# A change to a kernel

A Trainium2 kernel in raw Bass. Each change is traced through the code before it is run; then its result is given, and at the end why.

## The inputs

From the reference program:

~~~python
D_MODEL = 1024
BATCH = 1
SEQ = 512
DEPTH = 2
DEC_BATCH = 8
DEC_SEQ = 8
PAST_LEN = 4096
PAGE_SIZE = 128
POOL_WINDOWS = (2, 4, 8, 16)
POOL_GROUPS = 4
POOL_GW = D_MODEL // 16
POOL_W = POOL_GROUPS * POOL_GW
POOL_KEEP = max(POOL_WINDOWS) - 1
MLA_HEADS = 8
QK_NOPE = D_MODEL // 16
QK_ROPE = D_MODEL // 32
V_HEAD = D_MODEL // 16
Q_LORA = 3 * D_MODEL // 8
KV_LORA = D_MODEL // 4
ROPE_THETA = 10000.0
MLA_SCALE = (QK_NOPE + QK_ROPE) ** -0.5
Q_BLOCK = 128
GM_CHUNK = 128
GM_GROUPS = 4
GM_GC = D_MODEL // 16
GM_W = GM_GROUPS * GM_GC
D_FF = ((8 * D_MODEL // 3 + 255) // 256) * 256
CONV_W = 3
N_GATES = 3
IN_SIZES = (POOL_W, Q_LORA, KV_LORA, QK_ROPE, GM_W, GM_W, N_GATES * D_MODEL)
IN_COLS = sum(IN_SIZES)
IN_SPLITS = tuple(int(v) for v in np.cumsum(IN_SIZES)[:-1])
ALPHA = (2.0 * DEPTH) ** 0.25
BETA = (8.0 * DEPTH) ** -0.25
RMS_EPS = 1e-6
LN_EPS = 1e-5
kernel_name = "hybrid_pool_mla_gmlp_deepnorm_step"
~~~

The reference program's inputs, by name, type and shape:

~~~text
x_prompt: float32 [1, 512, 1024]
x_sample: float32 [8, 8, 1024]
cache_ckv: float32 [2, 320, 128, 256]
cache_kpe: float32 [2, 320, 128, 32]
state_pool: float32 [2, 8, 15, 256]
state_ffn: float32 [2, 8, 2, 5632]
page_table: int32 [8, 32]
w_in: float32 [2, 1024, 4512]
pool_w: float32 [2, 4, 64, 64]
pool_scale: float32 [2, 256]
w_pool_out: float32 [2, 256, 1024]
q_norm_g: float32 [2, 384]
w_uq: float32 [2, 384, 768]
kv_norm_g: float32 [2, 256]
w_uk: float32 [2, 256, 8, 64]
w_uv: float32 [2, 256, 8, 64]
w_mla_out: float32 [2, 512, 1024]
v_norm_g: float32 [2, 256]
v_norm_b: float32 [2, 256]
w_spatial: float32 [2, 4, 128, 128]
b_spatial: float32 [2, 4, 128]
w_gmlp_out: float32 [2, 256, 1024]
w_out: float32 [2, 1024, 1024]
ln1_g: float32 [2, 1024]
ln1_b: float32 [2, 1024]
w_up: float32 [2, 1024, 5632]
conv_w: float32 [2, 3, 5632]
conv_b: float32 [2, 5632]
w_down: float32 [2, 2816, 1024]
ln2_g: float32 [2, 1024]
ln2_b: float32 [2, 1024]
~~~

## The kernel

This version passes the check below. Parts that the changes do not touch are left out, as marked.

~~~python
from contextlib import ExitStack
import concourse.bass as bass
from concourse import mybir
F32 = mybir.dt.float32
F32R = mybir.dt.float32r
I32 = mybir.dt.int32
ALU = mybir.AluOpType
ACT = mybir.ActivationFunctionType
AX = mybir.AxisListType
P = 128
D = 1024
DT = D // P
SEQ = 512
DB, DS = 8, 8
NS = DB * DS
T = SEQ + NS
HT = T // 2
DEPTH = 2
PAGES = 32
WINDOWS = (2, 4, 8, 16)
KEEP = max(WINDOWS) - 1
HEADS, NOPE, ROPE, VH = 8, 64, 32, 64
QL, KL = 384, 256
QT, KT = QL // P, KL // P
FF = 2816
FT = FF // P
FH = FT // 2
SCALE = float((NOPE + ROPE) ** -0.5)
ALPHA = float((2.0 * DEPTH) ** 0.25)
RMS_EPS, LN_EPS = 1e-6, 1e-5
NEG = -1.0e30
KR0 = 256 + QL + KL
UV0 = KR0 + ROPE
GATE0 = UV0 + 512
EXTP = KEEP + SEQ
EXTS = KEEP + DS
# ... lines 37 to 49 stand in the diff
UW = FH * P
WSTEP = 128
IN_FIRST = (0, 1, 2, 3, 4, 10)
UP_FIRST = (0, 2, 4)
U_INA, U_IN, U_UQ, U_MIX, U_OUT, U_UPA = 0, 6, 18, 20, 52, 68
# ... lines 55 to 78 left out
BRANCH_W = B_BD + 4 * NS
N_MEET = 2
CONST_COLS = [("ident", 128), ("rot", 128), ("cos", T), ("sin", T), ("triu", 128), ("cmask", 128),
              ("two_i", 64), ("bmask", 64), ("ones", 128), ("sel", 512), ("swap", 128),
              ("ramp", 32), ("invw", 2), ("maskn", 256), ("pmod", 1)]
# ... lines 84 to 90 stand in the diff
        top = [0]
        def region(nbytes):
            base = top[0]
            top[0] += (nbytes + 31) // 32 * 32
            return base
        r_x = region(DT * TB)
        r_xs = region(2 * DT * TB)
        r_m = region(2 * FH * TB)
        r_y = region(4 * TB)
        r_z = region(11 * TB)
        r_q = region(18432)
# ... lines 102 to 108 stand in the diff
            return nc.alloc_sbuf_tensor_at("m_" + name, shape, dt, offset=base + offset, align_bytes=4)
        X = at("X", [P, DT, T], F32, r_x)
        XH = at("XH", [P, DT, T], F32R, r_xs)
        XL = at("XL", [P, DT, T], F32R, r_xs + DT * TB)
        LSQ = at("LSQ", [P, DT, T], F32, r_xs + DT * TB)
        Z = at("Z", [P, 10, T], F32, r_z)
        CQH = at("CQH", [P, QT, T], F32R, r_xs)
        CQL = at("CQL", [P, QT, T], F32R, r_xs + 3 * TB)
        QR = at("QR", [P, 2, T], F32, r_xs + 6 * TB)
        ROT = at("ROT", [P, 3, T], F32, r_xs + 8 * TB)
# ... lines 119 to 124 left out
        CKS = at("CKS", [P, KT, NS], F32, o); o += KT * NS * 4
        VN = at("VN", [NS, KL], F32, o); o += KL * 4
        CKH = at("CKH", [P, KT, T], F32R, o); o += KT * TB
        CKL = at("CKL", [P, KT, T], F32R, o); o += KT * TB
        assert o <= r_m + 17 * TB
        OAC = at("OAC", [P, DB, KL], F32, r_m + 17 * TB)
# ... lines 131 to 141 left out
        assert o <= r_m + 2 * FH * TB
        SQV = at("SQV", [P, 2, T], F32, o); o += 2 * TB
        assert o <= r_m + 2 * FH * TB
        DD = at("DD", [P, 2, T], F32, r_t)
        YA = at("YA", [P, 2, T], F32, r_y)
        YC = at("YC", [P, 2, T], F32, r_y + 2 * TB)
        YL = at("YL", [P, 4, T], F32R, r_y)
        OLS = at("OLS", [P, KT, 512], F32, r_q)
        WUKT = at("WUKT", [P, 4, KL], F32, r_q + 4096)
# ... lines 151 to 161 stand in the diff
        PRB = at("PRB", [P, 512], F32, r_t)
        o = r_t + 2048
        NMX = at("NMX", [P, DB, 5], F32, o); o += DB * 5 * 4
        SU = at("SU", [P, DB, 4], F32, o); o += DB * 16
        AL = at("AL", [P, DB, 4], F32, o); o += DB * 16
# ... lines 167 to 173 left out
        o = r_xs
# ... lines 175 to 177 left out
        WUKH = at("WUKH", [P, KT, 512], F32R, r_xs)
        WUKL = at("WUKL", [P, KT, 512], F32R, r_xs + 4096)
        WUVH = at("WUVH", [P, KT, 512], F32R, r_xs + 8192)
        WUVL = at("WUVL", [P, KT, 512], F32R, r_xs + 12288)
        assert o <= r_xs + 2 * DT * TB
        KNH = at("KNH", [P, 4, SEQ], F32R, r_z)
        KNL = at("KNL", [P, 4, SEQ], F32R, r_z + 8192)
        WUK2 = at("WUK2", [P, KT, 512], F32, r_q + 4096)
# ... lines 186 to 188 left out
        YBH = at("YBH", [P, 4, T], F32R, r_z)
        YBL = at("YBL", [P, 4, T], F32R, r_z + 4 * TB)
        SIG = at("SIG", [P, 3, T], F32, r_z + 8 * TB)
# ... lines 192 to 199 left out
        SFT = at("SFT", [P, 2 * FT, 16], F32, r_z + 22528)
        o = r_z
# ... lines 202 to 206 left out
        assert o <= r_z + 22528
# ... lines 208 to 210 left out
        WS = [at(f"WS{n}", [P, UW if n in (0, 1, 5, 6) else D], F32, o) for n, o in
              enumerate((r_w, r_w + UW * 4, r_m + 16 * TB, r_m + 16 * TB + D * 4, r_t, r_q + 3 * TB, r_q + 3 * TB + UW * 4))]
        WH = [at(f"WH{n}", [P, D if n in (2, 3) else UW], F32R, o) for n, o in
              enumerate((r_w + 2 * UW * 4, r_w + 3 * UW * 4, r_y, r_q + 8192, r_z, r_z + 2 * UW * 4))]
        WL = [at(f"WL{n}", [P, D if n in (2, 3) else UW], F32R, o) for n, o in
              enumerate((r_w + 4 * UW * 4, r_w + 5 * UW * 4, r_y + D * 4, r_q + 8192 + D * 4,
                         r_z + UW * 4, r_z + 3 * UW * 4))]
        CST = at("CST", [P, CONST_W], F32, r_c)
        PARS = at("PARS", [P, DEPTH * NPAR], F32, r_p)
        IDXS = at("IDXS", [P, 2, DB * NG], I32, r_i)
        PTB = at("PTB", [P, DB * PAGES], I32, r_z + 3 * TB)
        PTF = at("PTF", [P, 2, DB * NG], F32, r_z + 3 * TB + 1024)
# ... lines 223 to 227 left out
        col, C = 0, {}
        for name, n in CONST_COLS:
            C[name] = CST[:, col:col + n]
# ... lines 231 to 233 left out
        PS = ctx.enter_context(nc.psum_tensor("PS", [P, 8, 512], F32))
# ... lines 235 to 240 left out
        S = {}
        for names in (
# ... lines 243 to 253 left out
                "g_landed0 g_landed1 g_landed2 g_landed3 qs_turned",
                "in_mm in_max in_exp in_turned in_pt in_pv in_set even_mm kt_mm kt_act kt_dve s_mm s_max s_exp p_turned "
# ... lines 256 to 259 left out
                "sf_in e_prefix0 e_prefix1 e_free0 e_free1 c_ready silu h_ready h_hi h_lo",
        ):
            for name in names.split():
                S[name] = ctx.enter_context(nc.semaphore("s_" + name))
        def past(e):
# ... lines 265 to 270 stand in the diff
            e.drain().then_inc(S[mine], 1)
            for other in ("met_pe", "met_act", "met_dve"):
                e.wait_ge(S[other], l * N_MEET + k + 1)
            past(e)
        def half_of(half):
            return slice(half * HT, (half + 1) * HT)
        def param(l, c):
            return PARS[:, l * NPAR + c:l * NPAR + c + 1]
        def ln(n, half, k=DT):
# ... lines 280 to 284 left out
        def pair(par, rows=slice(0, P)):
            return PS[rows, 2 * par:2 * par + 2, 0:HT]
# ... lines 287 to 294 left out
        def _(sp):
# ... lines 296 to 311 left out
            for c in range(4):
                k = slice(2 * c, 2 * c + 2)
                sp.dma_start(X[:, k, 0:HT], x_t[:, k, 0:HT]).then_inc(S[f"x_in{c}"], 16)
            for l in range(DEPTH):
# ... lines 316 to 329 left out
                sp.wait_ge(S["pv_mm"], CREDIT["pv_mm"] + (l + 1) * NU2)
# ... lines 331 to 353 left out
        def _(pool):
            for name, n in CREDIT.items():
                pool.sem_inc(S[name], n)
            def norm(l, n, m0):
                def sum_up(half, k):
# ... lines 359 to 363 left out
                    pool.tensor_tensor(XS[:, h], X[:, 0, h] if k == 1 else XS[:, h], X[:, k, h], ALU.add)
# ... lines 365 to 367 left out
                def sum_squares(half, k):
                    pool.wait_ge(S["n_sq"], ln(n, half, k + 1))
                    h = half_of(half)
                    pool.tensor_tensor(SS[:, h], LSQ[:, 0, h] if k == 1 else SS[:, h], LSQ[:, k, h], ALU.add)
# ... lines 372 to 374 left out
                def add_bias(half, k):
                    pool.wait_ge(S["n_lo"], ln(n + 1, half, k + 1))
                    h = half_of(half)
                    pool.tensor_scalar(X[:, k, h], X[:, k, h], param(l, (C_1B, C_2B)[n % 2] + k), None, ALU.add)\
# ... lines 379 to 392 left out
            for l in range(DEPTH):
                pool.wait_ge(S["yc"], l + 1)
                past(pool)
                for u in range(NU2):
                    b, j = u // 4, u % 4
                    if u == 1:
                        for other in ("met_pe", "met_act", "met_dve"):
                            pool.wait_ge(S[other], l * N_MEET + 1)
                    if u == 3:
                        pool.wait_ge(S["s_mm"], l * NU2 + 1)
# ... lines 403 to 416 stand in the diff
        @block.scalar
        def _(act):
            def copy(out, in_):
                return nc.scalar.activation(out, in_, ACT.Copy)
# ... lines 421 to 431 left out
            act.dma_start(PTB[:, :], page_table.rearrange("b n -> (b n)").partition_broadcast(P))\
# ... lines 433 to 506 left out
            for l in range(DEPTH):
# ... lines 508 to 598 left out
                act.dma_start(o_kpe[bass.ds(l, 1)].rearrange("o r t -> (o r) t"), Z[0:ROPE, 5, :])\
# ... lines 600 to 610 left out
                copy(CKH[:, :, :], Z[:, 3:5, :]).then_inc(S["ck_hi"], 1)
                act.wait_ge(S["vn_mm"], l + 1)
                copy(VN[:, :], PS[0:NS, 1, 0:256])
                act.wait_ge(S["qs_mm"], l + 1)
                for ct in range(KT):
# ... lines 616 to 624 stand in the diff
                for t in range(4):
                    nc.scalar.activation(PRB[:, t * NS:(t + 1) * NS], PS[:, 7, t * NS:(t + 1) * NS], ACT.Exp,
                                         bias=MXI[:, t:t + 1], scale=-1.0,
                                         accum_out=SUI[:, t:t + 1]).then_inc(S["in_exp"], 1)
                act.wait_ge(S["in_turned"], l + 1)
                copy(PT[0:NS, :, :], PS[0:NS, 6, :].rearrange("p (t q) -> p t q", t=4)).then_inc(S["in_pt"], 1)
                def keys(u):
                    for half in range(2):
                        act.wait_ge(S["kt_mm"], l * NU2 + u + 2 * half + 1)
                        copy(KT2[:, half, 0, :], PS[:, 2 + 2 * half, :]).then_inc(S["kt_act"], 1)
                def probs(u):
                    act.wait_ge(S["p_turned"], l * NU2 + u + 1)
                    act.wait_ge(S["pv_mm"], CREDIT["pv_mm"] + l * NU2 + u)
                    if u == 0:
                        act.wait_ge(S["in_pv"], l + 1)
                    copy(PT[:, :, :], PS[:, 6, :].rearrange("p (j q) -> p j q", j=4)).then_inc(S["pt_ev"], 1)
# ... lines 641 to 650 stand in the diff
                for u in range(NU2):
                    if u % 4 == 0:
                        keys(u)
                    if u >= 1:
                        probs(u - 1)
                    exponentials(u)
                    if u == NU2 - 2:
                        act.wait_ge(S["wuk2_in"], (l + 1) * 16)
                        act.wait_ge(S["pv_mm"], CREDIT["pv_mm"] + l * NU2 + NU2 - 2)
                        copy(WUKH[:, :, :], WUK2[:, :, :]).then_inc(S["pre_hi"], 1)
                    if u == NU2 - 1:
# ... lines 662 to 670 left out
                probs(NU2 - 1)
# ... lines 672 to 674 left out
                copy(IDR[:, :], C["ident"])
                for z in (0, 2):
                    nc.scalar.activation(CM3[:, z * P:(z + 1) * P], C["ident"], ACT.Copy, scale=0.0)
                copy(CM3[:, P:2 * P], C["cmask"]).then_inc(S["pre_hi"], 1)
# ... lines 679 to 681 left out
                nc.scalar.activation(CEX[:, :, :], CDF[:, :, :], ACT.Exp).then_inc(S["cex"], 1)
# ... lines 683 to 687 left out
                def exponentials(u):
                    n = (u % 4 + 1) * P
                    act.wait_ge(S["a_max"], l * 16 + u + 1)
                    for e in range(2):
                        slot = 2 * (u % 2) + e
                        act.wait_ge(S["a_turned"], CREDIT["a_turned"] + l * 32 + 2 * u + e - 3)
                        nc.scalar.activation(PP[:, slot, 0:n], PS[:, slot, 0:n], ACT.Exp,
# ... lines 695 to 793 left out
        def _(pe):
# ... lines 795 to 871 left out
            ident = C["ident"]
            for l in range(DEPTH):
# ... lines 874 to 933 left out
                def turn_rope(u):
# ... lines 935 to 939 left out
                    for h in range(2):
                        mm = pe.matmul(PS[:, 6 + h, 0:HT], C["rot"], QR[:, u, h * HT:(h + 1) * HT], start=True, stop=True)
# ... lines 942 to 956 left out
                for i in range(4):
                    for ct in range(KT):
                        for e in range(2):
                            half = slice(64 * e, 64 * e + 64)
                            at0 = (ct * 4 + i) * NS
                            mm = pe.matmul(PS[:, 4 + e, at0:at0 + NS], WUKT[half, i, ct * P:(ct + 1) * P], QS[half, i, :],
# ... lines 963 to 966 left out
                for ct in range(KT):
                    mm = pe.transpose(PS[0:NS, 1, ct * P:(ct + 1) * P], Z[:, 3 + ct, SEQ:T], ident)
                mm.then_inc(S["vn_mm"], 1)
                for u in range(2):
                    pe.wait_ge(S["qpe"], l * 2 + u + 1)
                    for r in range(4):
                        h = 4 * u + r
                        mm = pe.matmul(PS[:, 0, h * NS:(h + 1) * NS], C["sel"][:, r * P:(r + 1) * P], QPE[:, u, SEQ:T],
# ... lines 975 to 977 left out
                for t in range(4):
                    out, q = PS[:, 7, t * NS:(t + 1) * NS], slice(t * P, (t + 1) * P)
                    for ct in range(KT):
                        pe.matmul(out, QSF[:, ct, q], CKS[:, ct, :], start=(ct == 0), stop=False)
                    mm = pe.matmul(out, QSP[0:ROPE, q], KPF[0:ROPE, SEQ:T], start=False, stop=True)
# ... lines 983 to 1033 stand in the diff
                    pe.wait_ge(S["kt_dve"], (l * NU2 + u) // 2 + 2)
                    nope_scores(u, 1).then_inc(S["s_mm"], 1)
# ... lines 1036 to 1057 stand in the diff
                    mm = pe.matmul(PS[:, 7 - t // 2, t % 2 * KL:(t % 2 + 1) * KL], PT[0:NS, t, :], VN[:, :], start=True, stop=True)
                mm.then_inc(S["in_pv"], 1)
# ... lines 1060 to 1085 stand in the diff
                        c = slice(i * P, (i + 1) * P)
                        mm = three(PS[:, i, :], WUKH[:, ct, c], WUKL[:, ct, c],
                                   CKH[:, ct, 0:SEQ], CKL[:, ct, 0:SEQ], ct == 0, ct == KT - 1)
                    mm.then_inc(S["kn_mm"], 1)
                def prompt_values(kt, bank):
                    for ct in range(KT):
                        c = slice(kt * P, (kt + 1) * P)
                        mm = three(PS[:, bank, :], CKH[:, ct, c], CKL[:, ct, c],
                                   WUVH[:, ct, :], WUVL[:, ct, :], ct == 0, ct == KT - 1)
# ... lines 1095 to 1098 left out
                pe.wait_ge(S["s_exp"], (l + 1) * NU2)
                turn_probs(NU2 - 1)
                prompt_keys(2)
                prompt_keys(3)
                values(NU2 - 1)
                pe.wait_ge(S["pre_lo"], 2 * l + 2)
                prompt_values(0, 6)
                pe.wait_ge(S["o_acc"], CREDIT["o_acc"] + (l + 1) * NU2)
                prompt_values(1, 7)
                pe.wait_ge(S["cmb"], l + 1)
                pe.matmul(PS[:, 4, 0:2 * DB], C["swap"], CMB[:, :, :].rearrange("p a b -> p (a b)"), start=True, stop=True)\
# ... lines 1110 to 1115 left out
                for ct in range(KT):
                    for b in range(DB):
                        mm = pe.matmul(PS[:, 2 + ct, b * NS:(b + 1) * NS], OAC[:, b, ct * P:(ct + 1) * P], DG[:, b, :],
# ... lines 1119 to 1122 left out
                def sample_values():
                    pe.wait_ge(S["ols"], l * 2 + 2)
                    for h in range(HEADS):
                        c = slice(h * NS, (h + 1) * NS)
                        for ct in range(KT):
                            mm = pe.matmul(PS[0:NS, 7, c], OLS[:, ct, c], WUV[:, ct, c], start=(ct == 0), stop=(ct == KT - 1))
                    mm.then_inc(S["v_mm"], 1)
                def scores(u):
                    i, qt = u // 4, u % 4
                    n, q = max(2, qt + 1) * P, slice(qt * P, (qt + 1) * P)
                    pe.wait_ge(S["a_exp"], CREDIT["a_exp"] + l * 32 + 2 * u - 2)
                    out = [PS[:, 2 * (u % 2) + e, :] for e in range(2)]
                    nope = [slice(64 * e, 64 * e + 64) for e in range(2)]
# ... lines 1136 to 1142 left out
                    at0 = max(0, qt - 1) * P
# ... lines 1144 to 1149 left out
                def turn_probs(u):
                    for e in range(2):
                        h = 2 * u + e
                        pe.wait_ge(S["a_exp"], CREDIT["a_exp"] + l * 32 + h + 1)
                        if h >= 3:
                            bank_of = h - 3
                            pe.wait_ge(S[f"a_pt{bank_of % 2}"], l * 16 + bank_of // 2 + 1)
                        for k in range(u % 4 + 1):
                            mm = pe.transpose(PS[:, 4 + h % 3, k * P:(k + 1) * P],
                                              PP[:, 2 * (u % 2) + e, k * P:(k + 1) * P], ident)
                        mm.then_inc(S["a_turned"], 1)
                def values(u):
                    i, qt = u // 4, u % 4
                    pe.wait_ge(S["a_yb"], CREDIT["a_yb"] + l * 16 + u)
                    for e in range(2):
                        pe.wait_ge(S[f"a_pt{e}"], l * 16 + u + 1)
                        for k in range(qt + 1):
                            at0 = qt * P + e * VH
# ... lines 1168 to 1224 left out
        def _(dve):
# ... lines 1226 to 1234 left out
            def centre(n, half, ks):
                h = half_of(half)
                for k in ks:
                    dve.wait_ge(S["n_sum"], 2 * n + half + 1)
                    dve.scalar_tensor_tensor(out=X[:, k, h], in0=PS[:, 4 + half, 0:HT], scalar=-1.0 / D,
                                             in1=X[:, k, h], op0=ALU.mult, op1=ALU.add).then_inc(S["n_xc"], 1)
# ... lines 1241 to 1248 left out
            def scaled(n, half, k):
# ... lines 1250 to 1252 left out
                dve.scalar_tensor_tensor(out=X[:, k, h], in0=X[:, k, h], scalar=param(n // 2, (C_1G, C_2G)[n % 2] + k),
                                         in1=RN[:, h], op0=ALU.mult, op1=ALU.mult).then_inc(S["n_xn"], 1)
            def normal_lo(n, half, k):
# ... lines 1256 to 1262 left out
                dve.scalar_tensor_tensor(out=XL[:, k, h], in0=X[:, k, h], scalar=param(n // 2, (C_1B, C_2B)[n % 2] + k),
                                         in1=XH[:, k, h].bitcast(F32), op0=ALU.add, op1=ALU.subtract).then_inc(S["n_lo"], 1)
            def half_passes(l, n, u0, m0, width, residual):
                for u in range(16):
# ... lines 1267 to 1269 left out
                    dve.scalar_tensor_tensor(out=x, in0=x, scalar=residual, in1=PS[:, 2 * par + half, 0:HT],
                                             op0=ALU.mult, op1=ALU.add).then_inc(S[f"mm_free{par}"], 1)
# ... lines 1272 to 1326 left out
                if k in (1, 3, 7):
                    weight_lo(U_INA + (0, 1, 2)[(k + 1) // 4])
            weight_lo(U_INA + 3)
            def page_rows():
# ... lines 1331 to 1343 stand in the diff
            for l in range(DEPTH):
                first_halves(l, 2 * l - 1, U_INA, U_IN)
                def branch_set_up():
                    if l == 0:
# ... lines 1348 to 1353 left out
                    dve.tensor_tensor(WST[:, :, :], WSN, C["triu"].rearrange("p (o t) -> p o t", o=1).to_broadcast([P, 4, P]),
                                      ALU.mult)
                    dve.tensor_tensor(BDW[:, :, :], BDI, C["bmask"][0:NS, :].rearrange("p (o c) -> p o c", o=1)
                                      .to_broadcast([NS, 4, NS]), ALU.mult).then_inc(S["mask"], 1)
# ... lines 1358 to 1363 left out
                def mean_square(k, bank, n, eps, sem):
                    dve.tensor_scalar(h2(RS[:, k, :]), pair(bank), 1.0 / n, eps, ALU.mult, ALU.add).then_inc(S[sem], 1)
# ... lines 1366 to 1368 left out
                def deviation(i):
                    for e, src in ((0, T1), (1, T2)):
                        half = slice(64 * e, 64 * e + 64)
                        inv = C["invw"][half, i:i + 1]
                        dve.scalar_tensor_tensor(out=DD[half, i, 0:SEQ], in0=src[half, i, KEEP:EXTP], scalar=inv,
                                                 in1=EX[half, i, KEEP:EXTP], op0=ALU.mult, op1=ALU.subtract)
                        ins = dve.scalar_tensor_tensor(
# ... lines 1376 to 1378 left out
                            op0=ALU.mult, op1=ALU.subtract)
                    ins.then_inc(S["dd"], 1)
                for m in range(11):
# ... lines 1382 to 1385 left out
                    if m == 2:
                        dve.wait_ge(S["v_sum"], l + 1)
                        for i in range(2):
                            ins = dve.scalar_tensor_tensor(out=h2(Z[:, 8 + i, :]), in0=pair(2), scalar=-1.0 / 256,
                                                           in1=h2(Z[:, 8 + i, :]), op0=ALU.mult, op1=ALU.add)
# ... lines 1391 to 1409 left out
                    if m == 7:
                        for k in range(QT):
                            dve.scalar_tensor_tensor(out=Z[:, k, :], in0=Z[:, k, :], scalar=param(l, C_QG + k),
                                                     in1=RS[:, 0, :], op0=ALU.mult, op1=ALU.mult).then_inc(S["q_lat"], 1)
# ... lines 1414 to 1462 left out
                def rope_query(u):
                    dve.wait_ge(S["rq_mm"], l * 2 + u + 1)
                    dve.tensor_tensor(h2(ROT[:, u, :]), pair(3), h2(C["sin"]), ALU.mult).then_inc(S["rq_ev"], 1)
                    dve.tensor_tensor(QPE[:, u, :], QR[:, u, :], C["cos"], ALU.mult)
                    dve.drain()
                    dve.tensor_tensor(QPE[:, u, :], QPE[:, u, :], ROT[:, u, :], ALU.add).then_inc(S["qpe"], 1)
                query_lo(0, 0)
                dve.wait_ge(S["kr_rot"], l + 1)
                dve.tensor_tensor(h2(ROT[:, 2, :]), pair(2), h2(C["sin"]), ALU.mult).then_inc(S["rot_read"], 1)
                dve.tensor_tensor(Z[:, 5, :], Z[:, 5, :], C["cos"], ALU.mult)
                dve.drain()
                dve.tensor_tensor(Z[:, 5, :], Z[:, 5, :], ROT[:, 2, :], ALU.add).then_inc(S["kpe"], 1)
                query_lo(1, 1)
                dve.wait_ge(S["z_ev"], (l + 1) * 16)
                dve.tensor_tensor(YC[:, :, :], YC[:, :, :], Z[:, 6:8, :], ALU.mult).then_inc(S["yc"], 1)
# ... lines 1478 to 1482 left out
                for ct in range(KT):
                    dst = QSF[:, ct, :].rearrange("p (b i e t) -> p i e b t", b=DB, i=4, e=2)[:, :, 1, :, :]
                    dve.tensor_copy(dst, PS[:, 5, ct * 256:(ct + 1) * 256].rearrange("p (i b t) -> p i b t", i=4, b=DB))
# ... lines 1486 to 1488 left out
                dve.tensor_copy(QSP[:, :].rearrange("p (b h t) -> p h b t", b=DB, h=HEADS),
# ... lines 1490 to 1495 left out
                dve.tensor_tensor(PS[:, 7, 0:4 * NS], PS[:, 7, 0:4 * NS], C["maskn"], ALU.add)
                dve.drain()
                for t in range(4):
                    out = PS[:, 7, t * NS:(t + 1) * NS]
                    dve.tensor_scalar(out, out, -SCALE, None, ALU.mult, ALU.min,
# ... lines 1501 to 1506 left out
                def keys(u):
                    for half in range(2):
                        dve.wait_ge(S["kt_mm"], l * NU2 + u + 2 * half + 2)
                        dve.tensor_copy(KT2[:, half, 1, :], PS[:, 3 + 2 * half, :]).then_inc(S["kt_dve"], 1)
# ... lines 1511 to 1517 stand in the diff
                    b, j = u // 4, u % 4
                    dve.wait_ge(S["s_exp"], l * NU2 + u + 1)
                    dve.wait_ge(S["pv_mm"], CREDIT["pv_mm"] + l * NU2 + u + 1)
                    dve.wait_ge(S["o_acc"], CREDIT["o_acc"] + l * NU2 + u)
                    al = AL[:, b, j:j + 1]
                    dve.scalar_tensor_tensor(out=LR[:, b:b + 1], in0=LR[:, b:b + 1], scalar=al, in1=SU[:, b, j:j + 1],
                                             op0=ALU.mult, op1=ALU.add)
                    dve.scalar_tensor_tensor(out=OAC[:, b, :], in0=OAC[:, b, :], scalar=al, in1=PS[:, 7, 0:KL],
                                             op0=ALU.mult, op1=ALU.add).then_inc(S["o_acc"], 1)
                keys(0)
# ... lines 1528 to 1537 left out
                for u in range(1, NU2):
                    if u % 4 == 0:
                        keys(u)
                    maximum(u)
                    accumulate(u - 1)
                    if u == NU2 - 2:
                        dve.wait_ge(S["pre_hi"], 3 * l + 1)
                        lo(WUKL[:, :, :], WUK2[:, :, :], WUKH[:, :, :]).then_inc(S["pre_lo"], 1)
                    if u == NU2 - 1:
# ... lines 1547 to 1551 left out
                accumulate(NU2 - 1)
# ... lines 1553 to 1597 left out
                def weighted(u):
# ... lines 1599 to 1603 left out
                    dve.tensor_tensor(YBT[:, qt, i * P:(i + 1) * P].rearrange("p (e v) -> p e v", e=2),
                                      PS[:, 7, qt * P:(qt + 1) * P].rearrange("p (e v) -> p e v", e=2),
                                      SUM[:, 1, u, :].rearrange("p (e o) -> p e o", o=1).to_broadcast([P, 2, VH]),
                                      ALU.mult).then_inc(S["a_yb"], 1)
# ... lines 1608 to 1624 left out
                with dve.Fori(0, DT) as i:
# ... lines 1626 to 1645 left out
                    dve.tensor_tensor(MX[:, :], MX[:, :], MT[:, :], ALU.add).then_inc(S["m_sum"], 1)
# ... lines 1647 to 1655 left out
                def up_tile(hf, j, width, halved=False, last=False):
                    n0 = (l * 2 + hf) * FH + j
                    u0 = l * NU + U_FFN[hf] + 2 * j
                    for par in range(2):
# ... lines 1660 to 1678 left out
                        dve.scalar_tensor_tensor(out=cc, in0=e[:, 0:CV - 2], scalar=tap(0), in1=cc,
                                                 op0=ALU.mult, op1=ALU.add).then_inc(S[f"e_free{par}"], 1)
# ... lines 1681 to 1698 left out
                for hf in range(2):
# ... lines 1700 to 1707 left out
                    up_tile(hf, FH - 1, UW, last=hf == 1)
                    if hf == 0:
                        dve.wait_ge(S["n_x"], ln(2 * l, 1))
                        for m in range(DT):
# ... lines 1712 to 1714 left out
                            dve.scalar_tensor_tensor(out=h2(x), in0=h2(x), scalar=ALPHA, in1=pair(par),
                                                     op0=ALU.mult, op1=ALU.add).then_inc(S[f"mm_free{par}"], 1)
                            weight_lo(l * NU + U_DOWN[0] + m + 2, UW if m < DT - 2 else D)
                        dve.drain()
                    else:
                        for u in (2, 3):
                            weight_lo(l * NU + U_DOWN[1] + u, UW)
                        half_passes(l, 2 * l + 1, U_DOWN[1], M_DOWN[1], UW, 1.0)
# ... lines 1723 to 1728 left out
def _constants():
    import numpy as np
    c = {name: np.zeros((P, n), np.float32) for name, n in CONST_COLS}
    p, t = np.arange(P), np.arange(T)
    c["ident"][:] = np.eye(P)
    c["ones"][:] = 1.0
    for d in range(P):
        if d % ROPE < ROPE // 2:
            c["rot"][d + ROPE // 2, d] = -1.0
        else:
            c["rot"][d - ROPE // 2, d] = 1.0
    pos = np.where(t < SEQ, t, PAGES * 128 + (t - SEQ) % DS).astype(np.float32)
    half = ROPE // 2
    inv = np.float32(10000.0) ** (-np.arange(half, dtype=np.float32) / np.float32(half))
    ang = (pos[None, :] * inv[p % half][:, None]).astype(np.float32).astype(np.float64)
    c["cos"][:], c["sin"][:] = np.cos(ang), np.sin(ang)
    c["triu"][:] = p[:, None] <= p[None, :]
    c["cmask"][:] = np.where(p[None, :] <= p[:, None], 0.0, NEG)
    s = np.arange(NS)
# ... lines 1748 to 1751 left out
    for i in range(2):
        w = np.where(p < 64, WINDOWS[2 * i], WINDOWS[2 * i + 1])[:, None]
        c["ramp"][:, 16 * i:16 * i + 16] = w / np.minimum(np.arange(16)[None, :] + 1, w)
        c["invw"][:, i:i + 1] = 1.0 / w
    c["swap"][:] = p[:, None] == (p[None, :] + 64) % P
# ... lines 1757 to 1763 stand in the diff
    out = np.zeros((DEPTH, NW, P, UW), np.float32)
    def put(l, u, *blocks):
        blocks = [b.reshape(-1, P, b.shape[1]).transpose(1, 0, 2) for b in blocks]
        flat = np.concatenate(blocks, axis=1).reshape(P, -1)
        out[l, u, :, 0:flat.shape[1]] = flat
    for l in range(DEPTH):
        w_in = w["w_in"][l]
        starts = [UV0 + 256, UV0 + 384, 256, 384, 512, 0, P, 256 + QL, 256 + QL + P, None, UV0, UV0 + P]
        for m, c0 in enumerate(starts):
            put(l, W_IN + m, np.tile(w_in[:, KR0:KR0 + ROPE], (1, 4)) if c0 is None else w_in[:, c0:c0 + P])
        heads = w["w_uq"][l].reshape(QL, HEADS, NOPE + ROPE)
        for u in range(2):
            four = heads[:, 4 * u:4 * u + 4]
            put(l, W_UQ + u, np.concatenate([four[:, :, 0:NOPE].reshape(QL, 256),
                                             four[:, :, NOPE:].reshape(QL, 128)], axis=1))
        for i in range(DT):
            c = slice(i * P, (i + 1) * P)
# ... lines 1781 to 1792 left out
    return out.reshape(DEPTH * NW, P, UW)
def _per_feature(a):
    import numpy as np
    return np.ascontiguousarray(a.reshape(a.shape[0], -1, P).transpose(2, 1, 0))
def _branch_inputs(w):
    import numpy as np
    out = np.zeros((DEPTH, P, BRANCH_W), np.float32)
    for l in range(DEPTH):
        out[l, :, B_SP:B_WS] = _per_feature(w["state_pool"][l].reshape(DB * KEEP, 256)).reshape(P, -1)
        out[l, :, B_WS:B_PW] = w["w_spatial"][l].transpose(2, 0, 1).reshape(P, -1)
        for g in range(4):
            half, i = slice(64 * (g % 2), 64 * (g % 2) + 64), g // 2
# ... lines 1805 to 1807 left out
            out[l, 0:NS, B_BD + g * NS:B_BD + (g + 1) * NS] = np.tile(w["w_spatial"][l, g, 0:DS, 0:DS].T, (DB, DB))
    return out
def _parameters(w):
    import numpy as np
    out = np.zeros((P, DEPTH, NPAR), np.float32)
    for l in range(DEPTH):
        rows = [w[n][l] for n in ("pool_scale", "q_norm_g", "kv_norm_g", "v_norm_g", "v_norm_b",
                                  "ln1_g", "ln1_b", "ln2_g", "ln2_b", "conv_w", "conv_b")]
        out[:, l, :] = np.concatenate([r.reshape(-1, P) for r in rows], axis=0).T
    return out
def _outputs(r):
    import numpy as np
    y = r["y"].transpose(2, 1, 0).reshape(T, D)
    ckv = r["ckv"].transpose(0, 3, 2, 1).reshape(DEPTH, T, KL)
    kpe = r["kpe"].transpose(0, 2, 1)
    pool_p = r["pool_p"].transpose(0, 3, 2, 1).reshape(DEPTH, 1, KEEP, 256)
    pool_s = r["pool_s"].transpose(0, 3, 2, 1).reshape(DEPTH, DB, KEEP, 256)
    tail = r["tail"].reshape(DEPTH, 2, P, 2, FH, 18).transpose(0, 5, 3, 1, 4, 2).reshape(DEPTH, 18, 2 * FF)
    return tuple(np.ascontiguousarray(a) for a in (
        y[None, 0:SEQ], y[SEQ:].reshape(DB, DS, D),
        ckv[:, 0:SEQ].reshape(DEPTH, 4, P, KL), kpe[:, 0:SEQ].reshape(DEPTH, 4, P, ROPE),
        ckv[:, SEQ:].reshape(DEPTH, DB, DS, KL), kpe[:, SEQ:].reshape(DEPTH, DB, DS, ROPE),
        pool_p, pool_s, tail[:, None, 0:2], tail[:, 2:].reshape(DEPTH, DB, 2, 2 * FF), r["gv"]))
_INS = ["x_t", "cache_rows", "cache_wide", "page_table", "branch_in", "w_uk", "w_ukt", "w_uv", "state_ffn_t",
        "params", "w_units", "consts"]
_OUTS = {"y": (P, DT, T), "ckv": (DEPTH, P, KT, T), "kpe": (DEPTH, ROPE, T), "pool_p": (DEPTH, P, 2, KEEP),
         "pool_s": (DEPTH, P, 2, DB * KEEP), "tail": (DEPTH, 2, P, 2 * FH, 18), "gv": (DEPTH, DB, DS, 256)}
def kernel(**inputs):
    import numpy as np
    import concourse.bacc as bacc
# ... lines 1838 to 1846 stand in the diff
            "w_ukt": w["w_uk"].reshape(DEPTH, KL, 4, P).transpose(0, 3, 2, 1),
            "state_ffn_t": np.stack([_per_feature(w["state_ffn"][l].reshape(2 * DB, 2 * FF)) for l in range(DEPTH)]),
            "params": _parameters(w), "w_units": _weight_units(w), "consts": _constants()}
    arrays, args = {}, []
    for name in _INS:
        a = np.ascontiguousarray(laid[name] if name in laid else w[name])
        arrays[f"in_{name}"] = a
        args.append(nc.dram_tensor(f"in_{name}", a.shape, mybir.dt.from_np(a.dtype), kind="ExternalInput").ap())
    for name, shape in _OUTS.items():
        args.append(nc.dram_tensor(f"out_{name}", shape, F32, kind="ExternalOutput").ap())
    build(nc, *args)
    r = run_bass_kernel_spmd(nc, [arrays], core_ids=[0])
    return _outputs({name: np.asarray(r.results[0][f"out_{name}"]) for name in _OUTS})
~~~

## The check

Each version is built for the chip and then run in the instruction-level simulator with its race detector on. The run must end, and the outputs must be finite and agree with the reference within bounds. A version can fail by a data race, a semaphore race, a deadlock, NaN or inf, wrong values, a read of memory that it has not written, or a refusal by the build. The simulator fills memory that was never written with NaN and refuses most reads of bytes that still belong to an earlier tile.

## Change 1, to the kernel above

~~~diff
--- before.py
+++ after.py
@@ -37,13 +37,15 @@
 EXT = EXTP + DB * EXTS
 CVP, CVS = 2 + SEQ, 2 + DS
 CV = CVP + DB * CVS
-GP = 4
+GP = 2
 NG = PAGES // GP
-NU2 = DB * NG // 2
+NQ = 4
+NU2 = DB * NG // NQ
 NF = 3
-ROW = 4 * KL + P
+HP = P // 2
+ROW = 2 * KL + HP
 KEYS_AT = ROW
-FROW = ROW + 8 * P
+FROW = ROW + 4 * P
 W_IN, W_UQ, W_MIX, W_OUT, W_FFN = 0, 12, 14, 46, 54
 W_HALF = 2 * FH + DT
 NW = W_FFN + 2 * W_HALF
@@ -84,7 +86,7 @@
 CONST_W = sum(n for _, n in CONST_COLS)
 def build(nc, x_t, cache_rows, cache_wide, page_table, branch_in, w_uk, w_ukt, w_uv, state_ffn_t, params,
           w_units, consts, o_y, o_ckv, o_kpe, o_pool_p, o_pool_s, o_tail, o_gv):
-    n_pool = cache_rows.shape[1] // 32
+    n_pool = cache_rows.shape[1] // HP
     ctx = ExitStack()
     with ctx:
         TB = T * 4
@@ -102,7 +104,7 @@
         r_w = region(6 * UW * 4)
         r_c = region(CONST_W * 4)
         r_p = region(2 * NPAR * 4)
-        r_i = region(2 * 64 * 4)
+        r_i = region(2 * DB * NG * 4)
         r_t = region(4608)
         base = (nc.sbuf_base + 31) // 32 * 32
         def at(name, shape, dt, offset):
@@ -151,11 +153,11 @@
         WUV = at("WUV", [P, KT, 512], F32, r_q + 8192)
         QSF = at("QSF", [P, KT, 512], F32, r_q + 12288)
         QSP = at("QSP", [P, 512], F32, r_q + 16384)
-        RAWT = at("RAWT", [P, 2, ROW], F32, r_z + 6 * TB)
-        RAWF = [at(f"RAWF{n}", [P, 2, FROW], F32, o) for n, o in enumerate((r_xs, r_xs + 2 * FROW * 4, r_w))]
-        assert 4 * FROW * 4 <= 2 * DT * TB
-        QSR = [at(f"QSR{c}", [P, KT, 512], F32, r_w + 2 * FROW * 4 + (c - 1) * 4096) for c in range(1, 4)]
-        assert 2 * FROW * 4 + 3 * 4096 <= 6 * UW * 4
+        RAWT = at("RAWT", [P, NQ, ROW], F32, r_z + 6 * TB)
+        RAWF = [at(f"RAWF{n}", [P, NQ, FROW], F32, o) for n, o in enumerate((r_xs, r_xs + NQ * FROW * 4, r_w))]
+        assert 2 * NQ * FROW * 4 <= 2 * DT * TB
+        QSR = at("QSR", [P, KT, 512], F32, r_w + NQ * FROW * 4)
+        assert NQ * FROW * 4 + 4096 <= 6 * UW * 4
         KT2 = at("KT2", [P, 2, KT, 512], F32, r_z)
         PT = at("PT", [P, 4, P], F32, r_z + 8192)
         DG = at("DG", [P, DB, NS], F32, r_t)
@@ -265,6 +267,10 @@
             e.sem_inc(S["past"], 1)
         def raw_of(u):
             return RAWF[u % 4 - 1] if u % 4 else RAWT
+        def score_bank(u):
+            return (0, 2, 0, 4)[u % 4]
+        def score_banks(u):
+            return PS[:, score_bank(u):score_bank(u) + 2, 0:256]
         def landings(l, u):
             return (l * NU2 + u) // 4 + 1
         def meet(e, mine, l, k):
@@ -403,14 +409,14 @@
                     pool.wait_ge(S["pv_mm"], CREDIT["pv_mm"] + l * NU2 + u - 3)
                     past(pool)
                     source = cache_wide if u % 4 else cache_rows
-                    for half in range(2):
-                        g = b * NG + half * 4 + j
+                    for q in range(NQ):
+                        g = b * NG + NQ * j + q
                         pool.indirect_dma_start(
-                            raw_of(u)[:, half, :], None, source.rearrange("l n c -> (l n) c"),
+                            raw_of(u)[:, q, :], None, source.rearrange("l n c -> (l n) c"),
                             bass.IndirectOffsetOnAxis(ap=IDXS[:, l, g:g + 1], axis=0))\
                             .then_inc(S[f"g_landed{u % 4}"], 16)
                 for n in range(4):
-                    pool.wait_ge(S[f"g_landed{n}"], 32 * landings(l, NU2 - 4 + n))
+                    pool.wait_ge(S[f"g_landed{n}"], 16 * NQ * landings(l, NU2 - 4 + n))
                 past(pool)
                 norm(l, 2 * l, M_OUT)
                 norm(l, 2 * l + 1, M_DOWN[1])
@@ -616,9 +622,9 @@
                     dst = QSF[:, ct, :].rearrange("p (b i e t) -> p i e b t", b=DB, i=4, e=2)[:, :, 0, :, :]
                     copy(dst, PS[:, 4, ct * 256:(ct + 1) * 256].rearrange("p (i b t) -> p i b t", i=4, b=DB))
                 meet(act, "met_act", l, 0)
-                for c in range(1, 4):
-                    for to, at0, n in ((0, 32 * c, P - 32 * c), (P - 32 * c, 0, 32 * c)):
-                        act.dma_start(QSR[c - 1][to:to + n, :, :], QSF[at0:at0 + n, :, :]).then_inc(S["qs_turned"], 16)
+                for e in range(2):
+                    act.dma_start(QSR[64 * e:64 * e + 64, :, :], QSF[64 - 64 * e:128 - 64 * e, :, :])\
+                        .then_inc(S["qs_turned"], 16)
                 act.dma_start(WUK2[:, :, :], w_uk[bass.ds(l, 1)].rearrange("o (k p) h n -> p (o k) (h n)", p=P))\
                     .then_inc(S["wuk2_in"], 16)
                 act.wait_ge(S["in_max"], l * 4 + 4)
@@ -641,10 +647,9 @@
                 def exponentials(u):
                     b, j = u // 4, u % 4
                     act.wait_ge(S["s_max"], l * NU2 + u + 1)
-                    banks = 4 if u % 4 else 2
-                    s0 = PS[:, 2:6, 0:P] if u % 4 else PS[:, 0:2, 0:256]
-                    nc.scalar.activation(PRB[:, :].rearrange("p (j k x) -> p k j x", j=4, k=banks),
-                                         s0.rearrange("p k (j x) -> p k j x", j=4), ACT.Exp,
+                    s0 = score_banks(u)
+                    nc.scalar.activation(PRB[:, :].rearrange("p (a k x) -> p k a x", a=4, k=2),
+                                         s0.rearrange("p k (a x) -> p k a x", a=4), ACT.Exp,
                                          bias=NMX[:, b, j + 1:j + 2], scale=-1.0, accum_out=SU[:, b, j:j + 1])
                     nc.scalar.activation(AL[:, b, j:j + 1], NMX[:, b, j:j + 1], ACT.Exp,
                                          bias=NMX[:, b, j + 1:j + 2], scale=-1.0).then_inc(S["s_exp"], 1)
@@ -983,51 +988,51 @@
                 mm.then_inc(S["in_mm"], 1)
                 def turn_keys(u, half):
                     for ct in range(KT):
-                        for j in range(4):
-                            c = j * KL + ct * P
-                            mm = pe.transpose(PS[:, 2 + 2 * half + ct, j * P:(j + 1) * P],
-                                              raw_of(u)[:, half, c:c + P], ident)
+                        for c in range(2):
+                            for j in range(2):
+                                at0 = j * KL + ct * P
+                                mm = pe.transpose(PS[:, 2 + 2 * half + ct, (2 * c + j) * P:(2 * c + j + 1) * P],
+                                                  raw_of(u)[:, 2 * half + c, at0:at0 + P], ident)
                         mm.then_inc(S["kt_mm"], 1)
-                def rope_scores(u, pages):
-                    if pages[0] == 1:
-                        pe.wait_ge(S["even_mm"], (l * NU2 + u) // 4 + 1)
-                    q = slice(u // 4 * 64, (u // 4 + 1) * 64)
-                    for s in pages:
-                        rows = slice(32 * s, 32 * s + 32)
-                        for half in range(2):
-                            out = PS[64 * half:64 * half + 64, s // 2, 0:256].rearrange("p (j s m) -> p j s m", j=4, s=2)
-                            mm = pe.matmul(out[:, :, s % 2, :], QSP[rows, q],
-                                           raw_of(u)[rows, half, 4 * KL:ROW].rearrange("p (j m) -> p j m", j=4),
-                                           start=(s % 2 == 0), stop=False)
-                    if pages[0] == 0:
+                def rope_scores(u, j, start=False, stop=False):
+                    if j == 1:
+                        pe.wait_ge(S["even_mm"], l * NU2 + u + 1)
+                    rows_of = slice(u // 4 * 64, (u // 4 + 1) * 64)
+                    for half in range(2):
+                        for c in range(2):
+                            for h in range(2):
+                                rows = slice(64 * h + 32 * j, 64 * h + 32 * j + 32)
+                                at0 = half * P + j * HP
+                                mm = pe.matmul(PS[64 * c:64 * c + 64, score_bank(u) + h, at0:at0 + HP], QSP[rows, rows_of],
+                                               raw_of(u)[rows, 2 * half + c, 2 * KL:ROW],
+                                               start=(start and half == 0), stop=(stop and half == 1))
+                    if j == 0:
                         mm.then_inc(S["even_mm"], 1)
+                    return mm
                 def nope_scores(u, ct):
-                    q = slice(u // 4 * 64, (u // 4 + 1) * 64)
-                    for k in range(2):
-                        for half in range(2):
-                            keys = KT2[:, half, ct, :].rearrange("p (j s m) -> p j s m", j=4, s=4)
-                            mm = pe.matmul(PS[64 * half:64 * half + 64, k, 0:256], QSF[:, ct, q], keys[:, :, 2 * k:2 * k + 2, :],
-                                           start=False, stop=(ct == KT - 1))
+                    rows_of = slice(u // 4 * 64, (u // 4 + 1) * 64)
+                    keys = KT2[:, :, ct, :].rearrange("p q (c j h m) -> p q c j h m", c=2, j=2, h=2)
+                    for h in range(2):
+                        for c in range(2):
+                            mm = pe.matmul(PS[64 * c:64 * c + 64, score_bank(u) + h, 0:256], QSF[:, ct, rows_of],
+                                           keys[:, :, c, :, h, :], start=False, stop=(ct == KT - 1))
                     return mm
                 def turn_probs(u):
                     for j in range(4):
                         mm = pe.transpose(PS[:, 6, j * P:(j + 1) * P], PRB[:, j * P:(j + 1) * P], ident)
                     mm.then_inc(S["p_turned"], 1)
                 def scores_by_feature(u, groups):
-                    q = slice(u // 4 * 64, (u // 4 + 1) * 64)
+                    rows_of = slice(u // 4 * 64, (u // 4 + 1) * 64)
                     for g in groups:
-                        for s in range(4):
-                            rows = slice(32 * s, 32 * s + 32)
-                            if g < 8:
-                                ct, c = g // 4, (g - s) % 4
-                                weights = QSF[rows, ct, q] if c == 0 else QSR[c - 1][rows, ct, q]
-                                at0 = KEYS_AT + g * P
-                            else:
-                                weights, at0 = QSP[rows, q], 4 * KL
-                            for half in range(2):
-                                mm = pe.matmul(PS[64 * half:64 * half + 64, 2 + s, 0:P], weights,
-                                               raw_of(u)[rows, half, at0:at0 + P], start=(g == 0), stop=(g == 8))
-                    return mm
+                        for half in range(2):
+                            for c in range(2):
+                                for h in range(2):
+                                    rows = slice(64 * h, 64 * h + 64)
+                                    weights = (QSF if g % 2 == h else QSR)[rows, g // 2, rows_of]
+                                    at0 = KEYS_AT + g * P
+                                    pe.matmul(PS[64 * c:64 * c + 64, score_bank(u) + h, half * P:(half + 1) * P], weights,
+                                              raw_of(u)[rows, 2 * half + c, at0:at0 + P],
+                                              start=(g == 0 and half == 0), stop=False)
                 def scores(u):
                     pe.wait_ge(S["kt_act"], (l * NU2 + u) // 2 + 2)
                     nope_scores(u, 0)
@@ -1036,22 +1041,23 @@
                 def values(u):
                     pe.wait_ge(S["pt_ev"], l * NU2 + u + 1)
                     pe.wait_ge(S["o_acc"], CREDIT["o_acc"] + l * NU2 + u)
-                    for j in range(4):
-                        for half in range(2):
-                            mm = pe.matmul(PS[64 * half:64 * half + 64, 7, 0:KL], PT[:, j, 64 * half:64 * half + 64],
-                                           raw_of(u)[:, half, j * KL:(j + 1) * KL], start=(j == 0), stop=(j == 3))
+                    for a in range(4):
+                        for c in range(2):
+                            j = a % 2
+                            mm = pe.matmul(PS[64 * c:64 * c + 64, 7, 0:KL], PT[:, a, 64 * c:64 * c + 64],
+                                           raw_of(u)[:, 2 * (a // 2) + c, j * KL:(j + 1) * KL], start=(a == 0), stop=(a == 3))
                     mm.then_inc(S["pv_mm"], 1)
                 def landed(u):
-                    pe.wait_ge(S[f"g_landed{u % 4}"], 32 * landings(l, u))
+                    pe.wait_ge(S[f"g_landed{u % 4}"], 16 * NQ * landings(l, u))
                 landed(0)
                 turn_keys(0, 0)
-                rope_scores(0, (0, 2))
+                rope_scores(0, 0, start=True)
                 turn_keys(0, 1)
                 pe.wait_ge(S["in_exp"], (l + 1) * 4)
                 for t in range(4):
                     mm = pe.transpose(PS[0:NS, 6, t * P:(t + 1) * P], PRB[:, t * NS:(t + 1) * NS], ident)
                 mm.then_inc(S["in_turned"], 1)
-                rope_scores(0, (1, 3))
+                rope_scores(0, 1)
                 scores(0)
                 pe.wait_ge(S["in_pt"], l + 1)
                 for t in range(4):
@@ -1060,26 +1066,25 @@
                 for u in range(1, NU2):
                     landed(u)
                     if u % 4 == 0:
-                        rope_scores(u, (0, 2))
+                        rope_scores(u, 0, start=True)
+                        turn_keys(u, 0)
                         pe.wait_ge(S["s_exp"], l * NU2 + u)
-                        turn_keys(u, 0)
                         turn_probs(u - 1)
                         turn_keys(u, 1)
-                        rope_scores(u, (1, 3))
+                        rope_scores(u, 1)
                         scores(u)
-                    elif u % 4 == 1:
+                    else:
                         if u == 1:
-                            pe.wait_ge(S["qs_turned"], (l + 1) * 96)
-                        scores_by_feature(u, range(0, 5))
+                            pe.wait_ge(S["qs_turned"], (l + 1) * 32)
+                        scores_by_feature(u, (0,))
+                        rope_scores(u, 0)
+                        scores_by_feature(u, (1,))
                         pe.wait_ge(S["s_exp"], l * NU2 + u)
                         if u == 1:
                             pe.wait_ge(S["in_set"], l + 1)
                         turn_probs(u - 1)
-                        scores_by_feature(u, range(5, 9)).then_inc(S["s_mm"], 1)
-                    else:
-                        pe.wait_ge(S["s_exp"], l * NU2 + u)
-                        turn_probs(u - 1)
-                        scores_by_feature(u, range(0, 9)).then_inc(S["s_mm"], 1)
+                        scores_by_feature(u, (2, 3))
+                        rope_scores(u, 1, stop=True).then_inc(S["s_mm"], 1)
                     values(u - 1)
                 def prompt_keys(i):
                     for ct in range(KT):
@@ -1331,13 +1336,13 @@
                 dve.wait_ge(S["table"], 16)
                 dve.wait_ge(S["consts"], 16)
                 for r in range(GP):
-                    quad = slice(32 * r, 32 * r + 32)
-                    dve.tensor_copy(PTF[quad, 0, :], PTB[quad, :].rearrange("p (n r) -> p n r", r=GP)[:, :, r])
+                    rows = slice(HP * r, HP * r + HP)
+                    dve.tensor_copy(PTF[rows, 0, :], PTB[rows, :].rearrange("p (n r) -> p n r", r=GP)[:, :, r])
                 dve.drain()
                 for ll in range(1, -1, -1):
-                    dve.tensor_scalar(PTF[:, ll, :], PTF[:, 0, :], 32.0, C["pmod"], ALU.mult, ALU.add)
+                    dve.tensor_scalar(PTF[:, ll, :], PTF[:, 0, :], float(HP), C["pmod"], ALU.mult, ALU.add)
                     dve.drain()
-                dve.tensor_scalar(PTF[:, 1, :], PTF[:, 1, :], float(n_pool * 32), None, ALU.add)
+                dve.tensor_scalar(PTF[:, 1, :], PTF[:, 1, :], float(n_pool * HP), None, ALU.add)
                 dve.drain()
                 dve.tensor_copy(IDXS[:, :, :], PTF[:, :, :])
                 dve.wait_ge(S["params"], 16)
@@ -1511,7 +1516,7 @@
                 def maximum(u):
                     b, j = u // 4, u % 4
                     dve.wait_ge(S["s_mm"], l * NU2 + u + 1)
-                    s0 = PS[:, 2:6, 0:P] if u % 4 else PS[:, 0:2, 0:256]
+                    s0 = score_banks(u)
                     dve.tensor_scalar(s0, s0, -SCALE, NMX[:, b, j:j + 1], ALU.mult, ALU.min,
                                       accum_out=NMX[:, b, j + 1:j + 2]).then_inc(S["s_max"], 1)
                 def accumulate(u):
@@ -1757,7 +1762,7 @@
     b = 2 * np.arange(4)[None, :, None] + p[:, None, None] // 64
     allowed = (s[None, None, :] // DS == b) & (s[None, None, :] % DS <= (p % DS)[:, None, None])
     c["maskn"][:] = np.where(allowed, 0.0, NEG).reshape(P, 4 * NS)
-    c["pmod"][:, 0] = p % 32
+    c["pmod"][:, 0] = p % HP
     return np.concatenate([c[name] for name, _ in CONST_COLS], axis=1)
 def _weight_units(w):
     import numpy as np
@@ -1838,9 +1843,9 @@
     from concourse.bass_utils import run_bass_kernel_spmd
     nc = bacc.Bacc("TRN2", target_bir_lowering=False, num_devices=1)
     w = {k: np.asarray(v) for k, v in inputs.items()}
-    rows = np.concatenate([w["cache_ckv"].reshape(DEPTH, -1, 32, 4 * KL), w["cache_kpe"].reshape(DEPTH, -1, 32, 4, ROPE)
-                           .transpose(0, 1, 4, 3, 2).reshape(DEPTH, -1, ROPE, P)], axis=3)
-    by_feature = w["cache_ckv"].reshape(DEPTH, -1, 32, 4, 8, 32).transpose(0, 1, 5, 4, 3, 2).reshape(DEPTH, -1, 32, 8 * P)
+    rows = np.concatenate([w["cache_ckv"].reshape(DEPTH, -1, HP, 2 * KL),
+                           w["cache_kpe"].reshape(DEPTH, -1, HP, 2, ROPE).transpose(0, 1, 3, 4, 2).reshape(DEPTH, -1, HP, HP)], axis=3)
+    by_feature = w["cache_ckv"].reshape(DEPTH, -1, HP, 2, 4, 64).transpose(0, 1, 5, 4, 3, 2).reshape(DEPTH, -1, HP, 4 * P)
     wide = np.concatenate([rows, by_feature], axis=3)
     x = np.concatenate([w["x_prompt"].reshape(SEQ, D), w["x_sample"].reshape(NS, D)], axis=0)
     laid = {"x_t": _per_feature(x), "cache_rows": rows.reshape(DEPTH, -1, ROW), "cache_wide": wide.reshape(DEPTH, -1, FROW), "branch_in": _branch_inputs(w),
~~~

### Trace

1. Hunks in order.
   - Constants: GP 2, NG 16, NQ 4, NU2 = 8·16/4 = 32 (before 8·8/2 = 32), HP 64, ROW 576, FROW 1088.
   - `n_pool` divides by HP.
   - `r_i` is sized by NG.
   - RAWT and RAWF become `[P, NQ, …]`; QSR becomes one tile.
   - New helpers `score_bank` and `score_banks`.
   - Pool gathers: four per unit on `g_landed{u % 4}`.
   - ACT: two QSR DMAs on `qs_turned`; the `exponentials` view.
   - PE: key turns, rope, nope and by-feature scores, `values`, and the unit loop (`even_mm`, `s_exp`, `qs_turned`).
   - DVE: page-row arithmetic and `maximum`.
   - Host: `pmod` and the cache layouts.

2. Space. RAWF is 4·1088·4 = 17408 bytes each, as was 2·2176·4. Two make 34816 of 36864. RAWT is 9216, unchanged. QSR ends at 21504 of 33792.
   Only `r_i` grows, from 512 to 1024. The sum of regions is 18432+36864+50688+9216+25344+18432+33792+11424+1760+1024+4608 = 211584, taking NPAR as 219 from `_parameters`. Against about 208 KiB that leaves about 1,200 bytes. `nc.sbuf_base` is not printed, so a small doubt stays; growth is 512.

3. PTF grows to 1024 bytes at `r_z + 3*TB + 1024`, ending at 3·TB+2048, below 4·TB since TB is 2304. PTB takes exactly the 1024 bytes before it. The extension stays inside Z row 3, which already held PTF, and inside WL4's span. No new neighbour is entered.

4. Are the gather indices right? Rows r = 0, 1 copy `PTB[..., r]` of 256 entries into 128 groups on partitions 0–63 and 64–127. Then index = page·64 + p%64, and layer 1 adds `n_pool * HP`. The table views `cache_rows` with 64 rows per page. Column `g = b*NG + NQ*j + q` runs 0..15 for b = 0 and 112..127 for b = 7, inside IDXS. Both start partitions are legal. Indexing closes.

5. Host layout. A row holds tokens 2m and 2m+1, 256 features each. The kpe transpose gives row 32·j+f, column m. `by_feature` gives row f, column g·128 + j·64 + m, with feature 64·g+f.
   In `scores_by_feature`, rows 64h..64h+63 are features g·64+f, which QSF keeps in ct = g//2 at partitions 64·(g%2)+f. When g%2 ≠ h, QSR is used: `QSR[64 * e:64 * e + 64]` from `QSF[64 - 64 * e:128 - 64 * e]` supplies the other half. For g = 1, h = 0, QSR[0:64] = QSF[64:128]. Correct.

6. Column agreement. By-feature writes `half*P + j*64 + m` in bank +h; rope writes `half * P + j * HP`. For the nope path, turned keys land at (2c+j)·128 + (h·64+m), viewed as `c j h m`, so `keys[:, :, c, :, h, :]` is [P, 2, 2, 64]: q·128 + j·64 + m, three free dims, 256 columns.
   PRB is laid out as a·128 + h·64 + m with a = 2·half+j. A turned block therefore has partition h·64+m, and `values` reads `raw_of(u)[:, 2 * (a // 2) + c, j * KL…]` with j = a%2. All four q and both tokens are used once.

7. Written bits. For u = 0, `rope_scores(0, 0, start=True)` starts only for half 0, clearing each (64c, bank+h) region. Half 1 and all of j = 1 then find clear bits in their columns and overwrite. Nope accumulates over all 256.
   For u = 1, g = 0 with half 0 clears, half 1 overwrites columns 128–255, and everything later adds. Some columns never see `stop=True`; the Trainium skill's PSUM page states `last_mm` has no observable effect. No partial sum is cleared midway.

8. Row-tile collision. Rope j = 0 and j = 1 use rows 64h and 64h+32 into the same bank, different 32-row tiles. The j = 1 call waits `even_mm` at l·32+u+1. Every unit now calls j = 0 first and increments once, so the count is u+1 in both branches: u = 0 gives 1, u = 31 gives 32, layer 1 u = 0 gives 33. The single increment sits on the last matmul, and the Trainium skill's TensorE page says matmuls complete in program order.
   By-feature h = 0 and h = 1 go to different banks. A 64-row tile and a rope tile in one bank overlap in physical rows, so they are not disjoint row tiles. The c halves are separate column tiles. No pair is left unordered.

9. Bank reuse, since scores now start before the `s_exp` wait. Banks are 0/1, 2/3, 0/1, 4/5.
   - u = 1 writes 2/3, holding turned keys: `scores(0)` has waited `kt_act` and `kt_dve` at 2, so both are evacuated.
   - u = 2 writes 0/1, unit 0's scores: at u = 1 PE waited `s_exp` ≥ 1.
   - u = 3 writes 4/5, turned keys, evacuated.
   - u = 4 writes 0/1 (unit 2 done, `s_exp` ≥ 3 at u = 3), then `turn_keys(4, 0)` in 2/3 ahead of the wait: unit 1 was done by `s_exp` ≥ 2 at u = 2. `turn_keys(4, 1)` in 4/5 follows `s_exp` ≥ 4, covering unit 3.
   - u = 31 is in 4/5. The calls for prompt keys 0 and 1 are not printed; banks 0/1 belonged to unit 30, released by `s_exp` ≥ 31 within unit 31. Keys 2 and 3 follow the full `s_exp` wait.

   Each `s_exp` follows `s_max`, so DVE's in-place write is covered too.

10. Could the moved turn deadlock? At u = 4 ACT does `keys(4)` first. It needs turned half 1, which needs `s_exp` = 4, already issued by ACT at u = 3. DVE's `keys(4)` likewise follows `maximum(3)`. KT2's old readers precede `kt_mm`. Bank 6 is refilled after `s_exp`, which ACT raises after `probs(u-2)`. No cycle.

11. DMA counts. Four gathers give 64 per unit; `16 * NQ * landings` asks 64 at u = 0..3, 128 at u = 4, and 1024 on each semaphore at the end of layer 1. A slot's next gather waits `pv_mm`, behind PE's `landed`, so no later increment fills an earlier wait. `qs_turned` gets 32 per layer and PE waits (l+1)·32. The QSF halves from DVE are ordered by the meet before the DMAs. Twice as many gathers share the Pool ring; the Trainium skill gives no number that this exceeds.

12. Operands. `maximum` and `exponentials` view [P, 2, 256] in PSUM, fp32, one PSUM input, and PRB's view matches [P, 2, 4, 64]. Matmul rows start at 0, 32, 64 or 96. QSP is read at all four 32-row groups, as the sel product fills all 128 partitions. Legal.

13. Weighing: layouts, counts and banks agree. The riskiest new access is `turn_keys(4, 0)` into banks 2/3 ahead of the wait; unit 2's `pe.wait_ge(S["s_exp"], l * NU2 + u)` closes it. Residual doubt lies in the SBUF total and the mixed row tiles. The forecast is a pass.

Verdict before the run: it passes the check (chance of passing: 86 in 100).

### Result

The version passed the check. It also gave the right result on a Trainium2 chip.

## Why change 1 passed

A near version failed with a data race:

~~~text
PsumBankConflict: PSUM bank conflict (core 0): PE WRITE(PS) and the earlier PE WRITE(PS) both use PSUM bank 2, partitions 0-31, and nothing orders them: the earlier instruction is PE instruction #841 and engine PE is only synchronized with PE instructions through #828. PSUM collision: two Tensor Engine matmuls from different row tiles (stationary operands at SBUF partitions 0 and 32, tiling mode 32x64) write the same PSUM bank quadrant (partitions 0-63 and 0-63) without ordering. The PE array runs different row tiles of one tiling mode concurrently; on trn2 this is NRT error 1004 (PSUM_COLLISION) at 4 or more fp32 columns per matmul and silently wrong sums at 1-2 columns.
[cut]
~~~

From that version to this one:

~~~diff
--- before.py
+++ after.py
@@ -996,4 +996,6 @@
                         mm.then_inc(S["kt_mm"], 1)
                 def rope_scores(u, j, start=False, stop=False):
+                    if j == 1:
+                        pe.wait_ge(S["even_mm"], l * NU2 + u + 1)
                     rows_of = slice(u // 4 * 64, (u // 4 + 1) * 64)
                     for half in range(2):
@@ -1005,4 +1007,6 @@
                                                raw_of(u)[rows, 2 * half + c, 2 * KL:ROW],
                                                start=(start and half == 0), stop=(stop and half == 1))
+                    if j == 0:
+                        mm.then_inc(S["even_mm"], 1)
                     return mm
                 def nope_scores(u, ct):
@@ -1048,5 +1052,5 @@
                 landed(0)
                 turn_keys(0, 0)
-                rope_scores(0, 0, start=True).then_inc(S["even_mm"], 1)
+                rope_scores(0, 0, start=True)
                 turn_keys(0, 1)
                 pe.wait_ge(S["in_exp"], (l + 1) * 4)
@@ -1054,5 +1058,4 @@
                     mm = pe.transpose(PS[0:NS, 6, t * P:(t + 1) * P], PRB[:, t * NS:(t + 1) * NS], ident)
                 mm.then_inc(S["in_turned"], 1)
-                pe.wait_ge(S["even_mm"], l * NU2 // 4 + 1)
                 rope_scores(0, 1)
                 scores(0)
@@ -1064,10 +1067,9 @@
                     landed(u)
                     if u % 4 == 0:
-                        rope_scores(u, 0, start=True).then_inc(S["even_mm"], 1)
+                        rope_scores(u, 0, start=True)
                         turn_keys(u, 0)
                         pe.wait_ge(S["s_exp"], l * NU2 + u)
                         turn_probs(u - 1)
                         turn_keys(u, 1)
-                        pe.wait_ge(S["even_mm"], (l * NU2 + u) // 4 + 1)
                         rope_scores(u, 1)
                         scores(u)
~~~

Change 1 makes every unit write both tokens' rope scores to one pair of banks, in separate columns. In `rope_scores`, the `rows` start at 64h for `j` 0 and at 64h + 32 for `j` 1, yet both write bank `score_bank(u) + h`. These are different row tiles in one bank quadrant. By the Trainium skill's PSUM page and the message, software must order them; PE queue order does not.

The kept line is `pe.wait_ge(S["even_mm"], l * NU2 + u + 1)`, met by the increment on the last `j == 0` matmul. TensorE matmuls complete in program order, so that increment covers all eight.

The near version waited and incremented only where `u % 4 == 0`. Its other units ran `rope_scores(u, 0)` and `rope_scores(u, 1, stop=True)` with no wait between that orders them. The message names bank 2 and stationary partitions 0 and 32. As rope writes, these fit `u % 4 == 1`, h = 0, `j` 0 against 1; unit 1, the first of these, is likely, though the message names no unit.

Before the change, the quad-row by-feature matmuls wrote a separate bank per s (`2 + s`), and the rope calls that shared a bank (`s // 2`) had their own `even_mm` wait.

The trace in hindsight. Step 8 decided it: it asked whether rope `j` 0 and 1 share a bank from different row tiles, and closed that with the per-unit `even_mm` count (1, 32, 33 recount correctly). 

Step 13 ranks `turn_keys(4, 0)` as riskiest and leaves mixed row tiles as residual doubt; the near run shows that the rope pair is the place that broke. The pass on simulator and chip settles the SBUF doubt of step 2, whose sum of 211584 recounts, and the Pool ring doubt of step 11 for these inputs. Step 9's first prompt-key calls and step 11's meet on the DVE side rested on left-out lines.

To carry over. When a change makes matmuls of one tiling mode with stationary operands at different start partitions accumulate into one PSUM bank quadrant, check that every loop branch, not only the first, has a wait or an explicit drain between the row tiles and that a wait's count matches the increments made by then.
